# A change to a kernel

A Trainium2 kernel in Tile for eight cores. Each change is traced through the code before it is run; then its result is given, and at the end why.

## The inputs

From the reference program:

~~~python
D_MODEL = 1024
BATCH = 1
SEQ = 1024
DEPTH = 1
A_HEAD_DIM = 64
A_WIDTH = D_MODEL // 2
A_HEADS = A_WIDTH // A_HEAD_DIM
CHUNK = 128
B_HEAD_DIM = 64
B_WIDTH = D_MODEL // 2
B_HEADS = B_WIDTH // B_HEAD_DIM
DILATED_PATTERNS = ((128, 1), (512, 4), (2048, 16))
BAND_BLOCK = 128
MIX_WIDTH = A_WIDTH + B_WIDTH
IN_COLS = 2 * A_WIDTH + 3 * B_WIDTH
N_EXPERTS = 32
TOP_K = 4
D_EXPERT = D_MODEL
SWIGLU_ALPHA = 1.702
SWIGLU_LIMIT = 7.0
MOE_BLOCK = 128
DN_ALPHA = (2 * DEPTH) ** 0.25
DN_BETA = (8 * DEPTH) ** -0.25
LN_EPS = 1e-5
kernel_name = "hybrid_sgu_dilated_attn_moe_deepnorm"
_first_inputs = setup_float32
_narrow_inputs = setup_float32
~~~

The reference program's inputs, by name, type and shape, before any split over the cores:

~~~text
x: bfloat16 [1, 1024, 1024]
w_in: bfloat16 [1, 1024, 2560]
sgu_w: bfloat16 [1, 8, 128, 128]
sgu_b: bfloat16 [1, 8, 128]
sgu_ln_g: bfloat16 [1, 512]
sgu_ln_b: bfloat16 [1, 512]
mix_norm_g: bfloat16 [1, 1024]
w_out: bfloat16 [1, 1024, 1024]
ln1_g: bfloat16 [1, 1024]
ln1_b: bfloat16 [1, 1024]
w_router: bfloat16 [1, 1024, 32]
b_router: bfloat16 [1, 32]
w_gate: bfloat16 [1, 32, 1024, 1024]
b_gate: bfloat16 [1, 32, 1024]
w_up: bfloat16 [1, 32, 1024, 1024]
b_up: bfloat16 [1, 32, 1024]
w_down: bfloat16 [1, 32, 1024, 1024]
b_down: bfloat16 [1, 32, 1024]
ln2_g: bfloat16 [1, 1024]
ln2_b: bfloat16 [1, 1024]
~~~

## The kernel

This version passes the check below.

~~~python
import math
import concourse.bass as bass
import concourse.tile as tile
from concourse import mybir
from concourse.masks import make_identity
FP32 = mybir.dt.float32
BF16 = mybir.dt.bfloat16
FP16 = mybir.dt.float16
I32 = mybir.dt.int32
U32 = mybir.dt.uint32
ALU = mybir.AluOpType
ACTF = mybir.ActivationFunctionType
AX = mybir.AxisListType
MESH = ("core_a", "core_b", "hbm")
GROUP = [list(range(8))]
P = 128
D = 1024
NT = 8
HD = 64
NE = 4
CAP = 256
ALPHA = 2.0**0.25
EPS = 1e-5
def input_shard_spec():
    return {
        "sgu_w": (None, MESH, None, None),
        "sgu_b": (None, MESH, None),
        "sgu_ln_g": (None, MESH),
        "sgu_ln_b": (None, MESH),
        "w_gate": (None, MESH, None, None),
        "b_gate": (None, MESH, None),
        "w_up": (None, MESH, None, None),
        "b_up": (None, MESH, None),
        "w_down": (None, MESH, None, None),
        "b_down": (None, MESH, None),
    }
def exchange(tc, dst, src, **pattern):
    with tc.collective(replica_groups=GROUP, shared_outs=[dst], sems=1) as cc:
        (recv,) = cc.sems
        inc = cc.remote_dma_broadcast_einops(dst, src, remote_sem=recv, **pattern)
        cc.wait_inc(recv, inc, acquire=[dst])
def kernel(tc, ins, outs):
    nc = tc.nc
    pid = nc.partition_id()
    out = outs[0]
    x = ins["x"][0]
    w_in = ins["w_in"][0]
    MM = nc.tensor.matmul
    hall = nc.dram_tensor("hall", [NT * P, D], BF16)
    yacc = [nc.dram_tensor(f"yacc{i}", [NT * P + 2 * P, D // 2], BF16) for i in range(2)]
    def after(inst, other):
        tc.add_manual_dep(
            inst.ins, other.ins.name, mybir.DependencyInfo(mybir.DependencyClass.Sync, mybir.DependencyReason.DATA),
            reason="keeps the DMA engines free for what comes before",
        )
    with (
        tc.sbuf_pool(name="const", bufs=1) as cp,
        tc.sbuf_pool(name="wts", bufs=7) as wp,
        tc.manual_schedule(),
    ):
        xs = wp.tile([P, NT, D], BF16, name="xs", tag="w")
        ident = cp.tile([P, P], BF16, name="ident")
        ident16 = cp.tile([P, P], FP16, name="ident16")
        ones = cp.tile([P, P], BF16, name="ones")
        below = cp.tile([P, P], BF16, name="below")
        slots = cp.tile([P, CAP], BF16, name="slots")
        nhalf = cp.tile([P, 8], FP32, name="nhalf")
        zero = cp.tile([P, 256], BF16, name="zero")
        ln1g = cp.tile([P, D], BF16, name="ln1g")
        ln1b = cp.tile([P, D], BF16, name="ln1b")
        wr = cp.tile([P, 8, 32], BF16, name="wr")
        br = cp.tile([1, 32], BF16, name="br")
        cols = cp.tile([P, 105], FP32, name="cols")
        h32 = cp.tile([P, D], FP32, name="h32")
        mix = cp.tile([P, NT, 2, HD], BF16, name="mix")
        rcv = cp.tile([P, 2, NT, HD], BF16, name="rcv")
        hrow = cp.tile([P, D], BF16, name="hrow")
        gsend = cp.tile([P, NT, 2 * NE], BF16, name="gsend")
        gown = cp.tile([P, NT, 2 * NE], BF16, name="gown")
        info = cp.tile([P, NT, NE, 4], BF16, name="info")
        mask = cp.tile([P, NT, NE], BF16, name="mask")
        incl = [cp.tile([P, NT, NE], BF16, name=f"incl{i}") for i in range(3)]
        posm = cp.tile([P, NT, NE], FP32, name="posm")
        cnt_i = cp.tile([P, NE + 1], I32, name="cnt_i")
        gidx = cp.tile([P, NE, 2], I32, name="gidx")
        sidx = cp.tile([P, NE, 2], I32, name="sidx")
        sgate = cp.tile([P, NE, 2], FP32, name="sgate")
        dummy = cp.tile([P, 2], FP32, name="dummy")
        lst = cp.tile([P, 2, 4], FP32, name="lst")
        tok = cp.tile([P, 2], FP32, name="tok")
        bad = cp.tile([P, 2], FP32, name="bad")
        ohs = [cp.tile([P, CAP], BF16, name=f"oh{r}") for r in range(NT)]
        outTs = [cp.tile([P, 8, CAP], BF16, name=f"outT{i}") for i in range(2)]
        gus = [cp.tile([P, 3, CAP], BF16, name=f"gus{i}") for i in range(3)]
        def rsqrt(t, n):
            nc.gpsimd.tensor_tensor(t, t, nhalf[:, 0:n], ALU.pow)
        pieces = [(e, nm, q) for e in range(NE) for nm in ("w_gate", "w_up", "w_down") for q in range(8)]
        wtiles = {}
        issued = []
        def stream(n, hold=None):
            for _ in range(min(n, len(pieces))):
                e, nm, q = pieces.pop(0)
                if q == 0:
                    wtiles[nm, e] = wp.tile([P, 8, D], BF16, name=f"{nm}{e}", tag="w")
                i = nc.sync.dma_start(out=wtiles[nm, e][:, q, :], in_=ins[nm][0, e, q * P : (q + 1) * P, :])
                if hold is not None:
                    after(i, hold)
                if len(issued) >= 4:
                    after(i, issued[-4])
                issued.append(i)
        with tc.sbuf_pool(name="front", bufs=1) as fp:
            wi = fp.tile([P, 8, 320], BF16, name="wi")
            sw = fp.tile([P, P], BF16, name="sw")
            rows = fp.tile([105, P], BF16, name="rows")
            sg = fp.tile([P, HD], BF16, name="sg")
            sbeta = fp.tile([P, HD], BF16, name="sbeta")
            xown = fp.tile([P, D], BF16, name="xown")
            xT = fp.tile([P, 8, NT * P], BF16, name="xT")
            uv = fp.tile([P, NT, P], FP32, name="uv")
            va = fp.tile([P, NT, HD], BF16, name="va")
            vc = fp.tile([P, NT, HD], BF16, name="vc")
            vn = fp.tile([P, NT, HD], BF16, name="vn")
            qT = fp.tile([HD, NT * P], BF16, name="qT")
            kT = fp.tile([HD, NT * P], BF16, name="kT")
            wT = fp.tile([P, P], BF16, name="wT")
            hb = fp.tile([P, 1], FP32, name="hb")
            mv = fp.tile([P, NT, 2], FP32, name="mv")
            rs = fp.tile([P, NT], FP32, name="rs")
            strip = fp.tile([P, 8, P], FP16, name="strip")
            def load_x(n):
                nc.sync.dma_start(out=xs[:, n, :], in_=x[n * P : (n + 1) * P, :])
            def load_wi(j):
                off = (0, 512, 2048, 1024, 1536)[j]
                nc.sync.dma_start(
                    out=wi[:, :, j * 64 : (j + 1) * 64],
                    in_=w_in[:, bass.ds(pid * 64 + off, 64)].rearrange("(k p) c -> p k c", p=P),
                )
            for step in (0, "u", 1, "v", "a", 2, "q", "k", 3, 4, 5, 6, 7):
                if isinstance(step, int):
                    load_x(step)
                else:
                    load_wi("uvaqk".index(step))
            nc.sync.dma_start(out=sg[:], in_=ins["sgu_ln_g"][0].partition_broadcast(P))
            nc.sync.dma_start(out=sbeta[:], in_=ins["sgu_ln_b"][0].partition_broadcast(P))
            nc.sync.dma_start(out=sw[:], in_=ins["sgu_w"][0, 0])
            for j, nm in enumerate(("b_gate", "b_up", "b_down")):
                nc.sync.dma_start(
                    out=rows[j * 32 : j * 32 + 32, :], in_=ins[nm][0].rearrange("e (f p) -> (e f) p", p=P)
                )
            nc.sync.dma_start(out=rows[96:104, :], in_=ins["mix_norm_g"][0].rearrange("(k p) -> k p", p=P))
            nc.sync.dma_start(out=rows[104:105, :], in_=ins["sgu_b"][0])
            wo = wp.tile([P, 8, D], BF16, name="wo", tag="w")
            for q in range(8):
                nc.sync.dma_start(out=wo[:, q, :], in_=ins["w_out"][0, q * P : (q + 1) * P, :])
            nc.sync.dma_start(out=xown[:], in_=x[bass.ds(pid * P, P), :])
            for t, nm in ((ln1g, "ln1_g"), (ln1b, "ln1_b")):
                nc.sync.dma_start(out=t[:], in_=ins[nm][0].partition_broadcast(P))
            nc.sync.dma_start(out=wr[:], in_=ins["w_router"][0].rearrange("(k p) e -> p k e", p=P))
            nc.sync.dma_start(out=br[:], in_=ins["b_router"][:, :])
            stream(10)
            nc.vector.memset(zero[:], 0.0)
            warm = cp.tile([1, 8], FP32, name="warm")
            nc.scalar.activation(warm[:], zero[0:1, 0:8], ACTF.Exp)
            make_identity(nc, ident[:])
            with tc.sbuf_pool(name="maskp", bufs=1) as mp:
                dist = mp.tile([P, P], FP32, name="dist")
                nc.gpsimd.iota(
                    dist[:], pattern=[[-1, P]], base=0, channel_multiplier=1, allow_small_or_imprecise_dtypes=True
                )
                disti = mp.tile([P, P], I32, name="disti")
                nc.gpsimd.iota(disti[:], pattern=[[-1, P]], base=P, channel_multiplier=1)
                nc.vector.tensor_copy(ident16[:], ident[:])
                nc.vector.memset(nhalf[:], -0.5)
                modi = mp.tile([P, 2, P], I32, name="modi")
                m16 = mp.tile([P, P], FP32, name="m16")
                m4 = mp.tile([P, P], FP32, name="m4")
                for i, (m, t) in enumerate(((15, m16), (3, m4))):
                    nc.vector.tensor_scalar(modi[:, i, :], disti[:], m, None, ALU.bitwise_and)
                    nc.vector.tensor_scalar(t[:], modi[:, i, :], 0.0, None, ALU.is_equal)
                le = mp.tile([P, P], FP32, name="le")
                nc.vector.tensor_scalar(le[:], dist[:], 0.0, None, ALU.is_le)
                cnt = mp.tile([P, 5, P], FP16, name="cnt")
                tmp = mp.tile([P, P], FP32, name="tmp")
                nc.vector.tensor_copy(cnt[:, 0, :], m16[:])
                nc.vector.tensor_tensor(tmp[:], m4[:], le[:], ALU.mult)
                nc.vector.tensor_tensor(cnt[:, 1, :], tmp[:], m16[:], ALU.add)
                nc.vector.tensor_tensor(cnt[:, 2, :], m4[:], m16[:], ALU.add)
                nc.vector.tensor_tensor(cnt[:, 3, :], cnt[:, 2, :], le[:], ALU.add)
                nc.vector.tensor_scalar(tmp[:], dist[:], 0.0, None, ALU.is_ge)
                nc.vector.scalar_tensor_tensor(cnt[:, 4, :], cnt[:, 2, :], 1.0, tmp[:], ALU.add, ALU.mult)
                lw = mp.tile([P, 5, P], FP16, name="lw")
                lt = mp.tile([P, 5, P], FP16, name="lt")
                nc.vector.tensor_scalar(lw[:], cnt[:], 0.0, -30000.0, ALU.is_equal, ALU.mult)
                for c in (2.0, 3.0):
                    nc.vector.tensor_scalar(lt[:], cnt[:], c, math.log(c), ALU.is_equal, ALU.mult)
                    nc.vector.tensor_tensor(lw[:], lw[:], lt[:], ALU.add)
                nc.gpsimd.tensor_copy(strip[:, 3:5, :], lw[:, 1:3, :])
                nc.gpsimd.tensor_copy(strip[:, 5:8, :], lw[:, 2:5, :])
                nc.gpsimd.tensor_copy(strip[:, 0:3, :], lw[:, 0:1, :].to_broadcast([P, 3, P]))
            with (
                tc.sbuf_pool(name="fwork", bufs=2) as fw,
                tc.psum_pool(name="pst", bufs=2) as pst,
                tc.psum_pool(name="pso", bufs=2) as pso,
            ):
                keep = {}
                pool = {}
                def spin(t, n):
                    for _ in range(n):
                        MM(t, zero[:, 0:P], zero[:], start=True, stop=True)
                def flip(n):
                    tp = (pso if n % 2 else pst).tile([P, 8, P], BF16, name="tp", tag="o" if n % 2 else "tp")
                    for k in range(8):
                        nc.tensor.transpose(tp[:, k, :], xs[:, n, k * P : (k + 1) * P], ident[:])
                    if n in (1, 3):
                        nc.scalar.copy(xT[:, :, n * P : (n + 1) * P], tp[:])
                    else:
                        nc.vector.tensor_copy(xT[:, :, n * P : (n + 1) * P], tp[:])
                def project(g):
                    c0 = g * 256
                    pu = pool["u"].tile([P, 512], FP32, name="pu", tag="pu", bufs=3)
                    pq = pst.tile([P, 512], FP32, name="pq", tag="tp")
                    if g > 1:
                        spin(pq[:, 256:512], 4)
                    for t in range(2):
                        for k in range(8):
                            MM(
                                pu[:, t * 192 : t * 192 + 192], xT[:, k, c0 + t * P : c0 + t * P + P], wi[:, k, 0:192],
                                start=k == 0, stop=k == 7,
                            )
                    keep["pu", g] = pu[:, 0:384].rearrange("p (t c) -> p t c", t=2)
                    gelu_a(g)
                    for k in range(8):
                        MM(pq[:, 0:256], wi[:, k, 192:320], xT[:, k, c0 : c0 + 256], start=k == 0, stop=k == 7)
                    nc.scalar.mul(qT[:, c0 : c0 + 256], pq[0:HD, 0:256], HD**-0.5)
                    nc.scalar.copy(kT[:, c0 : c0 + 256], pq[HD:P, 0:256])
                def gelu_a(g):
                    pu = keep["pu", g]
                    sq = fw.tile([P, 2, P], FP32, name="sq")
                    nc.scalar.activation(sq[:], pu[:, :, 0:P], ACTF.Square)
                    nc.gpsimd.tensor_scalar(sq[:], sq[:], 0.044715, 1.0, ALU.mult, ALU.add)
                    nc.scalar.copy(va[:, 2 * g : 2 * g + 2, :], pu[:, :, P:192])
                    keep["sq", g] = sq
                def gelu_b(g):
                    th = fw.tile([P, 2, P], FP32, name="th")
                    nc.vector.tensor_tensor(th[:], keep["sq", g][:], keep["pu", g][:, :, 0:P], ALU.mult)
                    nc.scalar.activation(th[:], th[:], ACTF.Tanh, scale=math.sqrt(2.0 / math.pi))
                    keep["th", g] = th
                def gelu_c(g):
                    nc.vector.scalar_tensor_tensor(
                        uv[:, 2 * g : 2 * g + 2, :], keep["th", g][:], 1.0, keep["pu", g][:, :, 0:P], ALU.add, ALU.mult
                    )
                    for n in (2 * g, 2 * g + 1):
                        st = fw.tile([P, 6], FP32, name="st", bufs=4)
                        nc.vector.bn_stats(st[:], uv[:, n, HD:P])
                        nc.vector.bn_aggr(mv[:, n, :], st[:])
                def scores(i):
                    nk = (i + 1) * P
                    s = pool["s"].tile([P, 512 if i < 4 else NT * P], FP32, name="s", tag="s", bufs=1 if i < 4 else 2)
                    for c0 in range(0, nk, 512):
                        w = min(512, nk - c0)
                        MM(s[:, c0 : c0 + w], qT[:, i * P : (i + 1) * P], kT[:, c0 : c0 + w], start=True, stop=False)
                        b0 = 7 - i + c0 // P
                        MM(s[:, c0 : c0 + w], ident16[:], strip[:, b0 : b0 + w // P, :], start=False, stop=True)
                    nm = fw.tile([P, 1], FP32, name="nm", bufs=4)
                    nc.vector.tensor_reduce(nm[:], s[:, 0:nk], AX.X, ALU.max, negate=True)
                    pr = fw.tile([P, NT * P], BF16, name="pr", bufs=3)
                    l = fw.tile([P, 1], FP32, name="l", bufs=4)
                    nc.scalar.activation(pr[:, 0:nk], s[:, 0:nk], ACTF.Exp, bias=nm[:], accum_out=l[:])
                    keep["p", i] = pr, l
                def weigh_a(i):
                    pr, l = keep["p", i]
                    pt = pst.tile([P, NT, P], BF16, name="pt", tag="tp")
                    ptb = fw.tile([P, NT, P], BF16, name="ptb", bufs=3)
                    for j in range(i + 1):
                        nc.tensor.transpose(pt[:, j, :], pr[:, j * P : (j + 1) * P], ident[:])
                    if i in (3, 5, 7):
                        nc.scalar.copy(ptb[:, 0 : i + 1, :], pt[:, 0 : i + 1, :])
                    else:
                        nc.vector.tensor_copy(ptb[:, 0 : i + 1, :], pt[:, 0 : i + 1, :])
                    keep["pt", i] = ptb
                def weigh_b(i):
                    ptb = keep["pt", i]
                    o = pso.tile([P, 512], FP32, name="o", tag="o")
                    spin(o[:, 256:512], 4)
                    for j in range(i + 1):
                        MM(o[:, 0:HD], ptb[:, j, :], va[:, j, :], start=j == 0, stop=j == i)
                    rl = fw.tile([P, 1], FP32, name="rl", bufs=4)
                    nc.vector.reciprocal(rl[:], keep["p", i][1][:])
                    nc.vector.tensor_scalar(mix[:, i, 1, :], o[:, 0:HD], rl[:], None, ALU.mult)
                def gate_prep():
                    tps = pst.tile([P, 8, P], BF16, name="tps", tag="tp")
                    nc.tensor.transpose(tps[:, 0, :], sw[:], ident[:])
                    nc.tensor.transpose(tps[:, 1, 0:105], rows[:], ident[0:105, 0:105])
                    nc.scalar.mul(wT[:], tps[:, 0, :], 0.5)
                    nc.scalar.copy(cols[:], tps[:, 1, 0:105])
                    nc.gpsimd.tensor_scalar(cols[:, 32:64], cols[:, 32:64], 1.0, None, ALU.add)
                    nc.gpsimd.affine_select(
                        out=wT[:], in_=wT[:], compare_op=ALU.is_ge, fill=0.0, base=0, pattern=[[1, P]],
                        channel_multiplier=-1,
                    )
                    nc.gpsimd.tensor_scalar(hb[:], cols[:, 104:105], 0.5, None, ALU.mult)
                def gate_norm():
                    bc = lambda t: t.unsqueeze(2).to_broadcast([P, NT, HD])
                    nc.gpsimd.tensor_tensor(uv[:, :, HD:P], uv[:, :, HD:P], bc(mv[:, :, 0]), ALU.subtract)
                    nc.gpsimd.tensor_scalar(rs[:], mv[:, :, 1], 4.0 * EPS, None, ALU.add)
                    rsqrt(rs[:], 8)
                    nc.gpsimd.tensor_tensor(vc[:], uv[:, :, HD:P], bc(rs[:]), ALU.mult)
                def gate():
                    bc = lambda t: t[:].unsqueeze(1).to_broadcast([P, NT, HD])
                    nc.vector.tensor_tensor(vc[:], vc[:], bc(sg), ALU.mult)
                    nc.vector.tensor_tensor(vn[:], vc[:], bc(sbeta), ALU.add)
                    pg = pso.tile([P, 512], FP32, name="pg", tag="o")
                    MM(pg[:], wT[:], vn[:], start=True, stop=True)
                    nc.vector.scalar_tensor_tensor(
                        mix[:, :, 0, :], pg[:].rearrange("p (n c) -> p n c", n=NT), hb[:], uv[:, :, 0:HD], ALU.add, ALU.mult
                    )
                with tc.psum_pool(name="ps1", bufs=2) as ps1:
                    pool["s"] = pool["u"] = ps1
                    idle = ps1.tile([P, 512], FP32, name="idle", tag="pu", bufs=3)
                    spin(idle[:, 0:256], 24)
                    flip(0)
                    flip(1)
                    flip(2)
                    project(0)
                    flip(3)
                    gelu_b(0)
                    flip(4)
                    project(1)
                    gelu_c(0)
                    flip(5)
                    gelu_b(1)
                    scores(0)
                    flip(6)
                    project(2)
                    gelu_c(1)
                    flip(7)
                    gelu_b(2)
                    scores(1)
                    weigh_a(0)
                    project(3)
                    gelu_c(2)
                    nc.vector.tensor_scalar(h32[:], xown[:], ALPHA, None, ALU.mult)
                    weigh_b(0)
                    gelu_b(3)
                    weigh_a(1)
                    scores(2)
                    weigh_b(1)
                    gelu_c(3)
                    weigh_a(2)
                    scores(3)
                    gate_norm()
                    gate_prep()
                with tc.psum_pool(name="pss", bufs=2) as pss:
                    pool["s"] = pss
                    scores(7)
                    weigh_b(2)
                    weigh_a(3)
                    scores(6)
                    weigh_b(3)
                    weigh_a(7)
                    scores(5)
                    gate()
                    weigh_b(7)
                    weigh_a(6)
                    scores(4)
                    weigh_b(6)
                    weigh_a(5)
                    weigh_b(5)
                    weigh_a(4)
                    weigh_b(4)
                    idle = pso.tile([P, 512], FP32, name="idle2", tag="o")
                    spin(idle[:, 0:256], 10)
            nc.gpsimd.memset(ones[:], 1.0)
            nc.gpsimd.memset(below[:], -1.0)
            nc.gpsimd.affine_select(
                out=below[:], in_=below[:], compare_op=ALU.is_ge, fill=0.0, base=0, pattern=[[-1, P]],
                channel_multiplier=1,
            )
            nc.gpsimd.iota(
                slots[:], pattern=[[1, CAP]], base=0, channel_multiplier=0, allow_small_or_imprecise_dtypes=True
            )
            nc.gpsimd.iota(
                info[:, :, :, 0], pattern=[[0, NT], [0, NE]], base=1, channel_multiplier=1,
                allow_small_or_imprecise_dtypes=True,
            )
            nc.gpsimd.iota(
                info[:, :, :, 1], pattern=[[1, NT], [0, NE]], base=0, channel_multiplier=0,
                allow_small_or_imprecise_dtypes=True,
            )
            nc.gpsimd.iota(
                dummy[:], pattern=[[P, 2]], base=NT * P, channel_multiplier=1, allow_small_or_imprecise_dtypes=True
            )
            exchange(tc, rcv[:], mix[:], rearrange="R p S a f -> S p a R f")
        with (
            tc.sbuf_pool(name="tok", bufs=1) as fp,
            tc.psum_pool(name="ps3", bufs=1) as pp,
        ):
            junk = fp.tile([P, NT, HD], BF16, name="junk")
            junk2 = fp.tile([P, NT, HD], BF16, name="junk2")
            ss = fp.tile([P, 2], FP32, name="ss")
            rr = fp.tile([P, 2], FP32, name="rr")
            mxT = fp.tile([P, NT, P], BF16, name="mxT")
            tp = pp.tile([P, 8, P], BF16, name="tp3")
            for k in range(8):
                j = k % 4
                nc.tensor.transpose(tp[:, k, :], rcv[:, k // 4, 2 * j : 2 * j + 2, :], ident[:])
            gain = cols[:, 96:104].unsqueeze(2).to_broadcast([P, 8, P])
            nc.scalar.activation(junk[:], rcv[:, 0], ACTF.Square, accum_out=ss[:, 0:1])
            nc.vector.tensor_tensor(mxT[:, 0:4, :], tp[:, 0:4, :], gain[:, 0:4, :], ALU.mult)
            got_mix = nc.vector.scalar_tensor_tensor(
                junk2[:], rcv[:, 1], 1.0, rcv[:, 1], ALU.mult, ALU.mult, accum_out=ss[:, 1:2]
            )
            for k in range(4, 8):
                nc.scalar.mul(mxT[:, k, :], tp[:, k, :], cols[:, 96 + k : 97 + k])
            nc.gpsimd.tensor_scalar(rr[:], ss[:], 1.0 / 512, EPS, ALU.mult, ALU.add)
            rsqrt(rr[:], 2)
            for t in gus + outTs:
                nc.gpsimd.memset(t[:], 0.0)
            stream(15, got_mix)
            st = fp.tile([P, 2, 6], FP32, name="st1")
            for hf in range(2):
                sl = slice(hf * 512, hf * 512 + 512)
                for part in range(2):
                    pm = pp.tile([P, 512], FP32, name=f"pm{hf}{part}")
                    for k in range(4):
                        MM(pm[:], mxT[:, part * 4 + k, :], wo[:, part * 4 + k, sl], start=k == 0, stop=k == 3)
                    nc.vector.scalar_tensor_tensor(
                        h32[:, sl], pm[:], rr[:, part : part + 1], h32[:, sl], ALU.mult, ALU.add
                    )
                nc.vector.bn_stats(st[:, hf, :], h32[:, sl])
            mv = fp.tile([P, 2], FP32, name="mv1")
            rs = fp.tile([P, 1], FP32, name="rs1")
            nc.vector.bn_aggr(mv[:], st[:])
            nc.gpsimd.tensor_scalar(rs[:], mv[:, 1:2], EPS, None, ALU.add)
            rsqrt(rs[:], 1)
            hlo = fp.tile([P, D], BF16, name="hlo")
            hT = [fp.tile([P, 8, P], BF16, name=f"hT{i}") for i in range(2)]
            tph = [pp.tile([P, 8, P], BF16, name=f"tph{i}") for i in range(2)]
            halves = [slice(0, 512), slice(512, 1024)]
            for sl in halves:
                nc.vector.scalar_tensor_tensor(h32[:, sl], h32[:, sl], mv[:, 0:1], ln1g[:, sl], ALU.subtract, ALU.mult)
            for sl in halves:
                nc.vector.scalar_tensor_tensor(h32[:, sl], h32[:, sl], rs[:], ln1b[:, sl], ALU.mult, ALU.add)
                nc.scalar.copy(hrow[:, sl], h32[:, sl])
            for hf, sl in enumerate(halves):
                nc.vector.tensor_tensor(hlo[:, sl], h32[:, sl], hrow[:, sl], ALU.subtract)
            for hf in range(2):
                ks = slice(hf * 4, hf * 4 + 4)
                for half, src in enumerate((hrow, hlo)):
                    for k in range(hf * 4, hf * 4 + 4):
                        nc.tensor.transpose(tph[half][:, k, :], src[:, k * P : (k + 1) * P], ident[:])
                nc.scalar.copy(hT[0][:, ks, :], tph[0][:, ks, :])
                nc.vector.tensor_copy(hT[1][:, ks, :], tph[1][:, ks, :])
            pl = pp.tile([P, 32], FP32, name="pl")
            MM(pl[:], ones[0:1, :], br[:], start=True, stop=False)
            for k in range(8):
                for half in range(2):
                    MM(pl[:], hT[half][:, k, :], wr[:, k, :], start=False, stop=half == 1 and k == 7)
            m8 = fp.tile([P, 8], FP32, name="m8")
            nc.vector.max(m8[:], pl[:])
            nmx = fp.tile([P, 1], FP32, name="nmx")
            nc.vector.tensor_scalar(nmx[:], m8[:, 0:1], -1.0, None, ALU.mult)
            ex = fp.tile([P, 32], FP32, name="ex")
            nc.scalar.activation(ex[:], pl[:], ACTF.Exp, bias=nmx[:])
            nc.scalar.activation(warm[:], ex[0:1, 0:8], ACTF.Sigmoid)
            gs = fp.tile([P, 1], FP32, name="gs")
            ge = fp.tile([P, 32], FP32, name="ge")
            nc.vector.scalar_tensor_tensor(ge[:], pl[:], m8[:, 3:4], ex[:], ALU.is_ge, ALU.mult, accum_out=gs[:])
            gr = fp.tile([P, 1], FP32, name="gr")
            nc.vector.reciprocal(gr[:], gs[:])
            hg = gsend[:].rearrange("p s (e j) -> p (s e) j", j=2)
            nc.vector.tensor_scalar(hg[:, :, 0], ge[:], gr[:], None, ALU.mult)
            nc.vector.scalar_tensor_tensor(hg[:, :, 1], ge[:], gr[:], hg[:, :, 0], ALU.mult, ALU.subtract)
            with tc.collective(
                replica_groups=GROUP, shared_outs=[hall[:, 0:512], gown[:], hall[:, 512:1024]], sems=3
            ) as cc:
                sems = cc.sems
                pat = "R p f -> S (R p) f"
                inc0 = cc.remote_dma_broadcast_einops(hall[:, 0:512], hrow[:, 0:512], remote_sem=sems[0], repeat=pat)
                inc1 = cc.remote_dma_broadcast_einops(
                    gown[:], gsend[:], remote_sem=sems[1], rearrange="R p S f -> S p R f"
                )
                inc2 = cc.remote_dma_broadcast_einops(
                    hall[:, 512:1024], hrow[:, 512:1024], remote_sem=sems[2], repeat=pat
                )
                cc.wait_inc(sems[1], inc1, acquire=[gown[:]])
                cc.wait_inc(sems[0], inc0, acquire=[hall[:, 0:512]])
                cc.wait_inc(sems[2], inc2, acquire=[hall[:, 512:1024]])
        with (
            tc.sbuf_pool(name="moe", bufs=1) as ep,
            tc.sbuf_pool(name="mwork", bufs=2) as ew,
            tc.psum_pool(name="psm", bufs=1) as pp,
        ):
            nc.vector.tensor_scalar(mask[:], gown[:, :, 0::2], 0.0, None, ALU.is_gt)
            prev = mask
            for st, nxt in zip((1, 2, 4), incl):
                nc.vector.tensor_copy(nxt[:, 0:st, :], prev[:, 0:st, :])
                nc.vector.tensor_tensor(nxt[:, st:, :], prev[:, st:, :], prev[:, : NT - st, :], ALU.add)
                prev = nxt
            pos = pp.tile([P, NT, NE], FP32, name="pos", tag="aux", bufs=1)
            MM(pos[:], below[:], mask[:], start=True, stop=False)
            MM(pos[:], ones[:], prev[:], start=False, stop=True)
            nc.vector.tensor_copy(info[:, :, :, 2:4], gown[:].rearrange("p r (e j) -> p r e j", j=2))
            nc.vector.scalar_tensor_tensor(posm[:], pos[:], 1.0, mask[:], ALU.add, ALU.mult)
            nc.vector.tensor_scalar(posm[:], posm[:], -1.0, None, ALU.add)
            def mark(e):
                for r in range(NT):
                    nc.vector.tensor_scalar(ohs[r][:], slots[:], posm[:, r, e : e + 1], None, ALU.is_equal)
            def find(values, to_read, to_add, gate):
                pls = pp.tile([P, 2, 4], FP32, name="pls", tag="aux", bufs=1)
                for b in range(2):
                    for r in range(NT):
                        MM(
                            pls[:, b, :], ohs[r][:, b * P : (b + 1) * P], values(r), start=r == 0, stop=r == NT - 1,
                        )
                nc.vector.tensor_copy(lst[:], pls[:])
                nc.vector.scalar_tensor_tensor(tok[:], lst[:, :, 1], 128.0, lst[:, :, 0], ALU.mult, ALU.add)
                nc.vector.tensor_scalar(to_read, tok[:], -1.0, 0.0, ALU.add, ALU.max)
                nc.vector.tensor_scalar(bad[:], tok[:], 0.0, None, ALU.is_equal)
                nc.vector.scalar_tensor_tensor(bad[:], dummy[:], 1.0, bad[:], ALU.add, ALU.mult)
                nc.vector.scalar_tensor_tensor(to_add, tok[:], -1.0, bad[:], ALU.add, ALU.add)
                nc.vector.tensor_tensor(gate, lst[:, :, 2], lst[:, :, 3], ALU.add)
            def place(e):
                find(lambda r: info[:, r, e, :], gidx[:, e, :], sidx[:, e, :], sgate[:, e, :])
            xg, xt, gathered = {}, {}, {}
            def gather(e):
                for b in range(2):
                    xg[e, b] = ew.tile([P, D], BF16, name="xg", tag="xg", bufs=4)
                    gathered[e] = nc.gpsimd.indirect_dma_start(
                        out=xg[e, b][:], out_offset=None, in_=hall[:, :],
                        in_offset=bass.IndirectOffsetOnAxis(ap=gidx[:, e, b : b + 1], axis=0),
                    )
            def turn(e):
                xt[e] = ew.tile([P, 8, CAP], BF16, name="xt", tag="xt")
                for b in range(2):
                    tp = pp.tile([P, 8, P], BF16, name="tpe", tag="tpe", bufs=2)
                    for k in range(8):
                        nc.tensor.transpose(tp[:, k, :], xg[e, b][:, k * P : (k + 1) * P], ident[:])
                    sl = slice(b * P, b * P + P)
                    if b:
                        nc.scalar.copy(xt[e][:, :, sl], tp[:])
                    else:
                        nc.vector.tensor_copy(xt[e][:, :, sl], tp[:])
            mark(0)
            place(0)
            pcnt = pp.tile([P, NE], FP32, name="pcnt", tag="aux", bufs=1)
            MM(pcnt[:], ones[:], incl[-1][:, NT - 1, :], start=True, stop=True)
            nc.vector.tensor_scalar(cnt_i[:, 0:NE], pcnt[:], 1.0, float(CAP), ALU.max, ALU.min)
            nc.vector.tensor_reduce(cnt_i[:, NE : NE + 1], pcnt[:], AX.X, ALU.max)
            gather(0)
            shapes = {}
            longest = nc.values_load(cnt_i[0:1, NE : NE + 1], min_val=0, max_val=NT * P)
            for eng in (nc.tensor, nc.scalar, nc.vector):
                for e in range(NE):
                    v = eng.value_load(cnt_i[0:1, e : e + 1], min_val=1, max_val=CAP)
                    sr = eng.shape_register(e)
                    eng.move_shape([sr], [[(1, v), (1, 1), (1, 1), (1, 1)]])
                    shapes[eng.engine, e] = sr
            def dyn(ap, eng, e):
                return ap.shape_from_register(shapes[eng.engine, e])
            stream(12, gathered[0])
            for ya in yacc:
                for r in range(5):
                    i = nc.sync.dma_start(
                        out=ya[r * 2 * P : (r + 1) * 2 * P, :].rearrange("(p t) (a c) -> p (t a) c", t=2, c=256),
                        in_=zero[:].unsqueeze(1).to_broadcast([P, 4, 256]),
                    )
                    after(i, issued[-4])
                    issued.append(i)
            stream(1000)
            ln2g = ep.tile([P, D], BF16, name="ln2g")
            ln2b = ep.tile([P, D], BF16, name="ln2b")
            for t, nm in ((ln2g, "ln2_g"), (ln2b, "ln2_b")):
                nc.sync.dma_start(out=t[:], in_=ins[nm][0].partition_broadcast(P))
            turn(0)
            acts = [ep.tile([P, 8, CAP], BF16, name=f"act{i}") for i in range(2)]
            def send(outT, hf, gate, to_add):
                sent = []
                for b in range(2):
                    tp = pp.tile([P, 4, P], BF16, name="tpo", tag="tpe", bufs=2)
                    for k in range(4):
                        nc.tensor.transpose(tp[:, k, :], outT[:, hf * 4 + k, b * P : (b + 1) * P], ident[:])
                    ob = ew.tile([P, 512], BF16, name="ob", tag="ob", bufs=4)
                    src = tp[:].rearrange("p a b -> p (a b)")
                    if b:
                        nc.scalar.mul(ob[:], src, gate[:, b : b + 1])
                    else:
                        nc.vector.tensor_scalar(ob[:], src, gate[:, b : b + 1], None, ALU.mult)
                    sent.append(
                        nc.gpsimd.indirect_dma_start(
                            out=yacc[hf][:, :], out_offset=bass.IndirectOffsetOnAxis(ap=to_add[:, b : b + 1], axis=0),
                            in_=ob[:], in_offset=None, compute_op=ALU.add,
                        )
                    )
                tc.declare_no_dep(sent[1].ins, sent[0].ins, reason="two blocks of an expert hold different tokens")
            def give(e, hf):
                send(outTs[e % 2], hf, sgate[:, e, :], sidx[:, e, :])
            def swiglu_a(e, f, pgu):
                g, u, sgm = (gus[f % 3][:, i, :] for i in range(3))
                nc.vector.tensor_scalar(
                    dyn(g, nc.vector, e), dyn(pgu[:, 0, :], nc.vector, e), cols[:, e * 8 + f : e * 8 + f + 1], 7.0,
                    ALU.add, ALU.min,
                )
                nc.scalar.activation(
                    dyn(u, nc.scalar, e), dyn(pgu[:, 1, :], nc.scalar, e), ACTF.Identity,
                    bias=cols[:, 32 + e * 8 + f : 33 + e * 8 + f],
                )
                nc.scalar.activation(dyn(sgm, nc.scalar, e), dyn(g, nc.scalar, e), ACTF.Sigmoid, scale=1.702)
            def swiglu_b(e, f):
                g, u, sgm = (gus[f % 3][:, i, :] for i in range(3))
                nc.vector.tensor_scalar(dyn(u, nc.vector, e), dyn(u, nc.vector, e), 8.0, -6.0, ALU.min, ALU.max)
                nc.vector.tensor_tensor(g, g, sgm, ALU.mult)
                nc.vector.tensor_tensor(acts[e % 2][:, f, :], u, g, ALU.mult)
            for e in range(NE):
                act, outT = acts[e % 2], outTs[e % 2]
                for f in range(8):
                    pgu = pp.tile([P, 2, CAP], FP32, name="pgu", tag="pgu", bufs=3)
                    for j, nm in enumerate(("w_gate", "w_up")):
                        w = wtiles[nm, e]
                        for k in range(8):
                            MM(
                                dyn(pgu[:, j, :], nc.tensor, e), w[:, k, f * P : (f + 1) * P],
                                dyn(xt[e][:, k, :], nc.tensor, e), start=k == 0, stop=k == 7,
                            )
                    swiglu_a(e, f, pgu)
                    if f:
                        swiglu_b(e, f - 1)
                    if f == 0 and e > 0:
                        give(e - 1, 1)
                    if f == 2 and e + 1 < NE:
                        mark(e + 1)
                    if f == 5 and e + 1 < NE:
                        place(e + 1)
                        gather(e + 1)
                swiglu_b(e, 7)
                if e + 1 < NE:
                    turn(e + 1)
                for d in range(8):
                    po = pp.tile([P, CAP], FP32, name="po", tag="po", bufs=2)
                    w = wtiles["w_down", e]
                    for k in range(8):
                        MM(
                            dyn(po[:], nc.tensor, e), w[:, k, d * P : (d + 1) * P], dyn(act[:, k, :], nc.tensor, e),
                            start=k == 0, stop=k == 7,
                        )
                    nc.scalar.activation(
                        dyn(outT[:, d, :], nc.scalar, e), dyn(po[:], nc.scalar, e), ACTF.Identity,
                        bias=cols[:, 64 + e * 8 + d : 65 + e * 8 + d],
                    )
                    if d == 4:
                        give(e, 0)
            give(NE - 1, 1)
            with tc.If(longest > CAP), tc.For_i(0, NE) as e:
                colw = ep.tile([P, 24], FP32, name="colw")
                posw = ep.tile([P, NT], FP32, name="posw")
                infow = ep.tile([P, NT, 4], BF16, name="infow")
                for j in range(3):
                    nc.vector.tensor_copy(colw[:, j * 8 : j * 8 + 8], cols[:, bass.ds(e * 8 + j * 32, 8)])
                nc.vector.tensor_copy(posw[:], posm[:, :, bass.ds(e, 1)].rearrange("p r o -> p (r o)"))
                nc.vector.tensor_copy(infow[:], info[:, :, bass.ds(e, 1), :].rearrange("p r o c -> p r (o c)"))
                ww = []
                for nm in ("w_gate", "w_up", "w_down"):
                    w = wp.tile([P, 8, D], BF16, name=f"{nm}_again", tag="w")
                    nc.sync.dma_start(
                        out=w[:], in_=ins[nm][0, bass.ds(e, 1)].rearrange("o (k p) c -> p (o k) c", p=P)
                    )
                    ww.append(w)
                with tc.For_i(1, NT * P // CAP):
                    gw = ep.tile([P, 2], I32, name="gw")
                    sw_ = ep.tile([P, 2], I32, name="sw_")
                    fw_ = ep.tile([P, 2], FP32, name="fw_")
                    nc.vector.tensor_scalar(posw[:], posw[:], float(CAP), None, ALU.subtract)
                    for r in range(NT):
                        nc.vector.tensor_scalar(ohs[r][:], slots[:], posw[:, r : r + 1], None, ALU.is_equal)
                    find(lambda r: infow[:, r, :], gw[:], sw_[:], fw_[:])
                    xw = ew.tile([P, 8, CAP], BF16, name="xw", tag="xt")
                    for b in range(2):
                        xr = ew.tile([P, D], BF16, name="xr", tag="xg", bufs=4)
                        nc.gpsimd.indirect_dma_start(
                            out=xr[:], out_offset=None, in_=hall[:, :],
                            in_offset=bass.IndirectOffsetOnAxis(ap=gw[:, b : b + 1], axis=0),
                        )
                        tp = pp.tile([P, 8, P], BF16, name="tpw", tag="tpe", bufs=2)
                        for k in range(8):
                            nc.tensor.transpose(tp[:, k, :], xr[:, k * P : (k + 1) * P], ident[:])
                        nc.vector.tensor_copy(xw[:, :, b * P : (b + 1) * P], tp[:])
                    act, outT = acts[0], outTs[0]
                    for f in range(8):
                        pgu = pp.tile([P, 2, CAP], FP32, name="pgw", tag="pgu", bufs=3)
                        for j in range(2):
                            for k in range(8):
                                MM(pgu[:, j, :], ww[j][:, k, f * P : (f + 1) * P], xw[:, k, :], start=k == 0, stop=k == 7)
                        g, u, sgm = (gus[f % 3][:, i, :] for i in range(3))
                        nc.vector.tensor_scalar(g, pgu[:, 0, :], colw[:, f : f + 1], 7.0, ALU.add, ALU.min)
                        nc.scalar.activation(u, pgu[:, 1, :], ACTF.Identity, bias=colw[:, 8 + f : 9 + f])
                        nc.scalar.activation(sgm, g, ACTF.Sigmoid, scale=1.702)
                        nc.vector.tensor_scalar(u, u, 8.0, -6.0, ALU.min, ALU.max)
                        nc.vector.tensor_tensor(g, g, sgm, ALU.mult)
                        nc.vector.tensor_tensor(act[:, f, :], u, g, ALU.mult)
                    for d in range(8):
                        po = pp.tile([P, CAP], FP32, name="pw", tag="po", bufs=2)
                        for k in range(8):
                            MM(po[:], ww[2][:, k, d * P : (d + 1) * P], act[:, k, :], start=k == 0, stop=k == 7)
                        nc.scalar.activation(outT[:, d, :], po[:], ACTF.Identity, bias=colw[:, 16 + d : 17 + d])
                    for hf in range(2):
                        send(outT, hf, fw_[:], sw_[:])
            ypc = wp.tile([P, 2, 8, 512], BF16, name="ypc", tag="w")
            z = ep.tile([P, D], FP32, name="z")
            st = ep.tile([P, 2, 6], FP32, name="st2")
            mv = ep.tile([P, 2], FP32, name="mv2")
            rs = ep.tile([P, 1], FP32, name="rs2")
            with tc.collective(replica_groups=GROUP, shared_outs=[ypc[:, 0], ypc[:, 1]], sems=2) as cc:
                sems = cc.sems
                incs = [
                    cc.remote_dma_broadcast_einops(
                        ypc[:, hf], yacc[hf][0 : NT * P, :], remote_sem=sems[hf], rearrange="R (S p) d -> S p R d"
                    )
                    for hf in range(2)
                ]
                for hf in range(2):
                    cc.wait_inc(sems[hf], incs[hf], acquire=[ypc[:, hf]])
            for hf, sl in enumerate(halves):
                py = pp.tile([P, 2, CAP], FP32, name="py", tag="pgu", bufs=3)
                py = py[:].rearrange("p a c -> p (a c)")
                for r in range(NT):
                    MM(py, ident[:], ypc[:, hf, r, :], start=r == 0, stop=r == NT - 1)
                nc.vector.scalar_tensor_tensor(z[:, sl], h32[:, sl], ALPHA, py, ALU.mult, ALU.add)
                nc.vector.bn_stats(st[:, hf, :], z[:, sl])
            nc.vector.bn_aggr(mv[:], st[:])
            nc.gpsimd.tensor_scalar(rs[:], mv[:, 1:2], EPS, None, ALU.add)
            rsqrt(rs[:], 1)
            fin = ep.tile([P, D], BF16, name="fin")
            for sl in halves:
                nc.vector.scalar_tensor_tensor(z[:, sl], z[:, sl], mv[:, 0:1], ln2g[:, sl], ALU.subtract, ALU.mult)
            for sl in halves:
                nc.vector.scalar_tensor_tensor(fin[:, sl], z[:, sl], rs[:], ln2b[:, sl], ALU.mult, ALU.add)
            full = wp.tile([P, NT, D], BF16, name="full", tag="w")
            exchange(tc, full[:], fin[:], repeat="R p f -> S p R f")
            nc.sync.dma_start(out=out[0].rearrange("(r p) d -> p r d", p=P), in_=full[:])
~~~

## The check

Each version is built for the chip and then run in the instruction-level simulator with its race detector on. The run must end, and the outputs must be finite and agree with the reference within bounds. A version can fail by a data race, a semaphore race, a deadlock, NaN or inf, wrong values, a read of memory that it has not written, or a refusal by the build. The simulator fills memory that was never written with NaN and refuses most reads of bytes that still belong to an earlier tile. Tile gives a tile its slot at its first write; tiles of one tag take their slots in the order in which the code first writes them, while other ready work may be reordered; a deadlock over slots is found when the kernel is built. The race detector takes semaphore waits and drains, with what follows from them, as order. Queue order serves between TensorE's matmuls and transposes, except in the row-tile case below; on another engine it does not order a compute instruction's write after an earlier compute instruction's read, whatever the distance. It also counts as data races, when nothing orders them, two engines on one PSUM bank and 32-partition quadrant, reads included; two matmuls from different row tiles of one tiling mode into one bank and quadrant; and two Pool instructions in which different Q7 cores both read or both write the same 16 partitions, the cores being counted from each operand's start partition. A wait on an engine's compute instruction covers its earlier compute instructions. Most reads of SBUF or PSUM bytes last written under another tensor's name are refused, padding included.

## Change 1, to the kernel above

~~~diff
--- before.py
+++ after.py
@@ -108,6 +108,16 @@
                 if len(issued) >= 4:
                     after(i, issued[-4])
                 issued.append(i)
+        def clear():
+            for ya in yacc:
+                for r in range(5):
+                    i = nc.sync.dma_start(
+                        out=ya[r * 2 * P : (r + 1) * 2 * P, :].rearrange("(p t) (a c) -> p (t a) c", t=2, c=256),
+                        in_=zero[:].unsqueeze(1).to_broadcast([P, 4, 256]),
+                    )
+                    if len(issued) >= 4:
+                        after(i, issued[-4])
+                    issued.append(i)
         with tc.sbuf_pool(name="front", bufs=1) as fp:
             wi = fp.tile([P, 8, 320], BF16, name="wi")
             sw = fp.tile([P, P], BF16, name="sw")
@@ -127,6 +137,7 @@
             mv = fp.tile([P, NT, 2], FP32, name="mv")
             rs = fp.tile([P, NT], FP32, name="rs")
             strip = fp.tile([P, 8, P], FP16, name="strip")
+            nc.vector.memset(zero[:], 0.0)
             def load_x(n):
                 nc.sync.dma_start(out=xs[:, n, :], in_=x[n * P : (n + 1) * P, :])
             def load_wi(j):
@@ -157,8 +168,8 @@
                 nc.sync.dma_start(out=t[:], in_=ins[nm][0].partition_broadcast(P))
             nc.sync.dma_start(out=wr[:], in_=ins["w_router"][0].rearrange("(k p) e -> p k e", p=P))
             nc.sync.dma_start(out=br[:], in_=ins["b_router"][:, :])
-            stream(10)
-            nc.vector.memset(zero[:], 0.0)
+            clear()
+            stream(18)
             warm = cp.tile([1, 8], FP32, name="warm")
             nc.scalar.activation(warm[:], zero[0:1, 0:8], ACTF.Exp)
             make_identity(nc, ident[:])
@@ -238,6 +249,8 @@
                     sq = fw.tile([P, 2, P], FP32, name="sq")
                     nc.scalar.activation(sq[:], pu[:, :, 0:P], ACTF.Square)
                     nc.gpsimd.tensor_scalar(sq[:], sq[:], 0.044715, 1.0, ALU.mult, ALU.add)
+                    for t in (outTs[0:1], outTs[1:2], gus[0:2], gus[2:3])[g]:
+                        nc.gpsimd.memset(t[:], 0.0)
                     nc.scalar.copy(va[:, 2 * g : 2 * g + 2, :], pu[:, :, P:192])
                     keep["sq", g] = sq
                 def gelu_b(g):
@@ -414,8 +427,6 @@
                 nc.scalar.mul(mxT[:, k, :], tp[:, k, :], cols[:, 96 + k : 97 + k])
             nc.gpsimd.tensor_scalar(rr[:], ss[:], 1.0 / 512, EPS, ALU.mult, ALU.add)
             rsqrt(rr[:], 2)
-            for t in gus + outTs:
-                nc.gpsimd.memset(t[:], 0.0)
             stream(15, got_mix)
             st = fp.tile([P, 2, 6], FP32, name="st1")
             for hf in range(2):
@@ -503,8 +514,8 @@
             nc.vector.tensor_copy(info[:, :, :, 2:4], gown[:].rearrange("p r (e j) -> p r e j", j=2))
             nc.vector.scalar_tensor_tensor(posm[:], pos[:], 1.0, mask[:], ALU.add, ALU.mult)
             nc.vector.tensor_scalar(posm[:], posm[:], -1.0, None, ALU.add)
-            def mark(e):
-                for r in range(NT):
+            def mark(e, tiles=range(NT)):
+                for r in tiles:
                     nc.vector.tensor_scalar(ohs[r][:], slots[:], posm[:, r, e : e + 1], None, ALU.is_equal)
             def find(values, to_read, to_add, gate):
                 pls = pp.tile([P, 2, 4], FP32, name="pls", tag="aux", bufs=1)
@@ -548,6 +559,12 @@
             nc.vector.tensor_scalar(cnt_i[:, 0:NE], pcnt[:], 1.0, float(CAP), ALU.max, ALU.min)
             nc.vector.tensor_reduce(cnt_i[:, NE : NE + 1], pcnt[:], AX.X, ALU.max)
             gather(0)
+            mark(1)
+            place(1)
+            gather(1)
+            idle = pp.tile([P, CAP], FP32, name="idle3", tag="po", bufs=2)
+            for _ in range(24):
+                MM(idle[:], zero[:, 0:P], zero[:], start=True, stop=True)
             shapes = {}
             longest = nc.values_load(cnt_i[0:1, NE : NE + 1], min_val=0, max_val=NT * P)
             for eng in (nc.tensor, nc.scalar, nc.vector):
@@ -559,14 +576,6 @@
             def dyn(ap, eng, e):
                 return ap.shape_from_register(shapes[eng.engine, e])
             stream(12, gathered[0])
-            for ya in yacc:
-                for r in range(5):
-                    i = nc.sync.dma_start(
-                        out=ya[r * 2 * P : (r + 1) * 2 * P, :].rearrange("(p t) (a c) -> p (t a) c", t=2, c=256),
-                        in_=zero[:].unsqueeze(1).to_broadcast([P, 4, 256]),
-                    )
-                    after(i, issued[-4])
-                    issued.append(i)
             stream(1000)
             ln2g = ep.tile([P, D], BF16, name="ln2g")
             ln2b = ep.tile([P, D], BF16, name="ln2b")
@@ -627,9 +636,7 @@
                         swiglu_b(e, f - 1)
                     if f == 0 and e > 0:
                         give(e - 1, 1)
-                    if f == 2 and e + 1 < NE:
-                        mark(e + 1)
-                    if f == 5 and e + 1 < NE:
+                    if f == 1 and 0 < e < NE - 1:
                         place(e + 1)
                         gather(e + 1)
                 swiglu_b(e, 7)
@@ -647,6 +654,8 @@
                         dyn(outT[:, d, :], nc.scalar, e), dyn(po[:], nc.scalar, e), ACTF.Identity,
                         bias=cols[:, 64 + e * 8 + d : 65 + e * 8 + d],
                     )
+                    if e + 2 < NE:
+                        mark(e + 2, [d])
                     if d == 4:
                         give(e, 0)
             give(NE - 1, 1)
~~~

### Trace

1. Hunks, in order.
 - `clear()` added: ten SP DMAs from `zero` into `yacc[0]` and `yacc[1]`, appended to `issued`.
 - `nc.vector.memset(zero[:], 0.0)` moved ahead of the first loads.
 - `stream(10)` becomes `clear()` then `stream(18)`: tag `w`, 7 slots.
 - `gelu_a(g)` takes over the Pool memsets of `outTs` and `gus`; the old loop goes.
 - `mark` gets a `tiles` argument.
 - `mark(1)`, `place(1)`, `gather(1)` and 24 matmuls into `idle3` (tag `po`) before the register loads: tags `aux`, `xg`, `po`.
 - The old clearing loop after `stream(12, gathered[0])` goes.
 - `mark` at f==2 goes; place/gather move from f==5 to f==1 for e = 1, 2; `mark(e + 2, [d])` enters the down loop for e = 0, 1.

2. `clear()`. Row ranges are `r*256 .. (r+1)*256` for r = 0..4, so 1280 rows, equal to `NT*P + 2*P`. Each destination is 256 rows by 512 columns, viewed with t=2 and c=256 as [128, 4, 256]; the source is `zero[:].unsqueeze(1).to_broadcast([P, 4, 256])`. The shapes agree and the repeat is only on the source. `issued` starts empty, which would make `issued[-4]` fail; the guard `if len(issued) >= 4` covers the first four.

3. Is `zero` written before these DMAs read it? The memset now stands above `load_x`, in the same tile and name, and is VectorE's first instruction. Tile sees the read after write and gives SP a wait. The `warm` activation and the spins read it later still.

4. The removed clearing loop stood ahead of the scatter-adds. Do the adds still follow the zeros? `give(0, 0)` writes `yacc[hf][:, :]` by an accumulating DMA, and the Trainium skill's DMA page warns that such an add must wait for earlier writes of the same bytes. The writes are still recorded against the same DRAM tensors earlier in the program, so the dependency stays. `declare_no_dep(sent[1], sent[0])` drops only the edge between two blocks; the wait for the clears stands on the Pool queue before either is issued. The broadcasts of `yacc[hf]` into `ypc` read rows 0..1023 after the adds, unchanged.

5. Slots of tag `w`. `xs` is 1, `wo` 2. Pieces 1-18 make gate0 (8), up0 (8) and two of down0: tiles 3, 4, 5. `stream(15, got_mix)` reaches piece 33: the rest of down0, gate1, one of up1: tiles 6 and 7. All seven slots are then used with nothing to evict. `stream(12, gathered[0])` reaches piece 45: up1 finishes at 40, and down1 begins as tile 8 in the slot of `xs`, whose last reader is `flip(7)`. Tile 9, gate2, takes the slot of `wo`, read last in the output projection. Tile 10, up2, waits for gate0's last matmul in e = 0.

6. Can SP stall so that this last wait closes a cycle? Expert 0 needs pieces 1-24, issued by `stream(15)`, and expert 1 needs up to 48. Pieces 46-48 still belong to down1 and precede the first tile that waits on expert 0. ln2g and ln2b are queued after everything and are needed only at the end. `stream(15)` waits for `got_mix`, which needs the first exchange; that comes earlier in the code and depends on no later SP work. No cycle.

7. Memsets: g = 0 clears `outTs[0]`, g = 1 `outTs[1]`, g = 2 `gus[0]`, `gus[1]`, g = 3 `gus[2]`. All four `project` calls happen, so all five tiles are covered. The full-width reads (`nc.vector.tensor_tensor(g, g, sgm, ALU.mult)`, the transposes of `outT`) therefore meet finite bytes beyond the dynamic count. The tiles belong to `cp`, bufs 1, so no later pool takes them. All Pool operands start at partition 0, so the core split is the same for each.

8. Early expert 1. Question: does `mark(1)` overwrite `ohs` while `find` for expert 0 still reads them? VectorE writes, TensorE reads; Tile records the write after read on each `ohs[r]` and VectorE waits for the matmul. `lst`, `tok` and `bad` are rewritten by the same engine with the tracked dependencies that Tile emits. `gidx[:, 1, :]` and `sidx[:, 1, :]` are other bytes than those `gather(0)` reads.

9. Tag `aux`, one slot: pos, pls(0), pcnt, pls(1), then pls(2), pls(3). The two reads of `pcnt` into `cnt_i` precede `mark(1)` on VectorE, so pls(1) gets its slot without a later instruction. `cnt_i` is not touched by `find`, so the register loads see the same values.

10. Tag `xg`, four slots: experts 0 and 1 fill all. `gather(2)`, at e = 1, f = 1, needs the slots read by `turn(0)`, before the loop. `gather(3)`, at e = 2, needs those read by `turn(1)`, at the end of e = 0. Both releases precede.

11. Loop order of placements. e = 0: nothing at f = 1, `turn(1)` uses gather(1), then d = 0..7 performs `mark(2, [d])`, all eight tiles. e = 1, f = 1: `place(2)`, `gather(2)`; `turn(2)`; then mark(3). e = 2: `place(3)`, `gather(3)`, `turn(3)`, and no mark since 4 < 4 is false. e = 3: nothing. mark(3) follows the matmuls of place(2) in the same pass and replaces `ohs` only after them. Every expert gets right slots.

12. `idle3` is [128, 256] fp32, 1 KiB in one `po` bank; tags aux 1, tpe 2, pgu 3, po 2 still total 8 banks. Does an unread tile hold its slot? Its accessors are only the 24 matmuls, so its release follows them, and the first `po` tiles start with `start=True`. TensorE alone touches the bank then.

13. The dynamic fallback reuses `ohs`, `find` and the tags after the loop with the same balance; `posm` is unmodified there and `mark` is not called.

14. Weighing: no fault remains. The riskiest access is `mark(e + 2, [d])`, which overwrites `ohs` between placements; `if f == 1 and 0 < e < NE - 1:` places the consuming matmuls before the next overwrite, with Tile's dependency between them. The forecast is a pass.

Verdict before the run: it passes the check (chance of passing: 90 in 100).

### Result

The version passed the check.

## Why change 1 passed

A near version read memory that it had not written, or went out of bounds:

~~~text
concourse.bass_interp.WorkerFailure: Worker process crashed during simulation: 1 (exit code 1), 2 (exit code 1), 3 (exit code 1), 4 (exit code 1), 5 (exit code 1), 6 (exit code 1), 7 (exit code 1), 8 (exit code 1)
Worker 1 raised RuntimeError: Attempt to read data for sbuf tensor zero_116 (id: 13) accessed memory that's uninitialized
(The other workers' errors are in this exception's `raised`, and on stderr.)
~~~

From that version to this one:

~~~diff
--- before.py
+++ after.py
@@ -138,4 +138,5 @@
             rs = fp.tile([P, NT], FP32, name="rs")
             strip = fp.tile([P, 8, P], FP16, name="strip")
+            nc.vector.memset(zero[:], 0.0)
             def load_x(n):
                 nc.sync.dma_start(out=xs[:, n, :], in_=x[n * P : (n + 1) * P, :])
@@ -170,5 +171,4 @@
             clear()
             stream(18)
-            nc.vector.memset(zero[:], 0.0)
             warm = cp.tile([1, 8], FP32, name="warm")
             nc.scalar.activation(warm[:], zero[0:1, 0:8], ACTF.Exp)
~~~

The place that could most easily have broken is `clear()`. It moves the ten zeroing DMAs to the front of the kernel, and each reads `in_=zero[:].unsqueeze(1).to_broadcast([P, 4, 256])`. The line that keeps this right is `nc.vector.memset(zero[:], 0.0)`, now above `load_x` and so ahead of `clear()` in program order. Tile tracks dependencies in the order in which the code accesses a tile, so SP waits for the memset before these DMAs.

The near version differs only in that line's place: it had the memset after `clear()` and `stream(18)`. There the DMAs read `zero` with no earlier write; the later memset could only become a write after a read. All eight workers crashed, and worker 1 reports that sbuf tensor `zero_116` "accessed memory that's uninitialized". The message names no instruction. The reader is a DMA of `clear()`, since no other printed line before that memset reads `zero`.

In the kernel before the change the memset stood early and the clearing loop came after `stream(12, gathered[0])`, so program order protected it. The guard `if len(issued) >= 4:` likewise covers `clear()`, which now runs while `issued` is still empty. The rule comes from Tile's dependency tracking in the code's order, and the message confirms its breach.

The trace in hindsight. Step 3 decided it: it asked whether `zero` is written before the DMAs read it and named the moved memset. Step 2 closed the empty `issued` list. Two false details: step 5's neighbour, step 6, says ln2g and ln2b are "queued after everything"; the store of `out` and the `_again` weight loads stand later on the same queue. Step 10 puts `turn(1)` "at the end of e = 0"; it stands between the f loop and the d loop, still before `gather(3)`. Neither alters the conclusion. Step 14 named the `ohs` overwrite as riskiest, while the near failure lay in `zero`. The pass settles for the simulator the doubts over slots and waits; nothing of it was run on a chip.

To carry over. When DMAs that read a constant tile are moved earlier, check that the instruction filling the tile stands before them in the code, because Tile orders a read only after writes already traced.
